# A change to a kernel

A Trainium2 kernel in raw Bass. Each change is traced through the code before it is run; then its result is given, and at the end why.

## The inputs

From the reference program:

~~~python
D_MODEL = 1024
BATCH = 1
SEQ = 256
DEPTH = 2
CHUNK = 64
PLE_DIM = 256
N_A = DEPTH // 2
N_B = DEPTH - N_A
POOL_WINDOWS = (2, 4, 8, 16)
N_POOL_GROUPS = len(POOL_WINDOWS)
POOL_GROUP_DIM = D_MODEL // N_POOL_GROUPS
POOL_WMAX = max(POOL_WINDOWS)
SB_HEADS = 16
SB_HEAD_DIM = D_MODEL // SB_HEADS
SB_SCALE = SB_HEAD_DIM ** -0.5
Q_BLOCK = 128
EPS = 1e-6
MLA_HEADS = 8
MLA_NOPE = 64
MLA_ROPE = 32
MLA_V = 64
MLA_QK = MLA_NOPE + MLA_ROPE
MLA_Q_RANK = 256
MLA_KV_RANK = 128
ROPE_THETA = 10000.0
MOBA_HEADS = 8
MOBA_HEAD_DIM = 64
MOBA_W = MOBA_HEADS * MOBA_HEAD_DIM
MOBA_BLOCK = 256
MOBA_TOPK = 3
MOBA_Q_CHUNK = 16
S5_GROUP = 16
S5_GROUPS = D_MODEL // S5_GROUP
S5_STATE = 64
S5_CHUNK = 128
DT_MIN = 1e-3
DT_MAX = 1e-1
D_FF = 4 * D_MODEL
N_EVEN = (DEPTH + 1) // 2
N_ODD = DEPTH // 2
IN_SIZES = [MLA_Q_RANK, MLA_KV_RANK, MLA_ROPE, MOBA_W, MOBA_W, MOBA_W]
IN_COLS = sum(IN_SIZES)
IN_SPLITS = [int(v) for v in np.cumsum(IN_SIZES)[:-1]]
def setup_inputs(seed=0):
    out = dict(first_inputs(seed))
    for name, value in second_inputs(seed + 1).items():
        if name != "x":
            out[name + "_2"] = value
    return out
def setup_inputs(seed=0):
    import zlib
    import numpy as np
    out = dict(_drawn_inputs(seed))
    spreads = {}
    factors = {'a_norm': 2.715,
     'a_scale': 3.822,
     'kv_norm': 5.144,
     'k_norm': 8.0,
     'b_norm': 5.034,
     'b_q_norm': 8.0,
     'mix_norm_g_2': 6.69,
     'g_cq_2': 8.0,
     'g_ckv_2': 8.0,
     'g_qn_mla_2': 8.0,
     'g_kn_mla_2': 8.0,
     'g_qn_moba_2': 8.0,
     'g_kn_moba_2': 8.0,
     'lam_re_2': 64.0,
     'lam_im_2': 34.816,
     'log_dt_2': 39.88,
     'b_re_2': 46.808,
     'b_im_2': 50.288,
     'c_re_2': 48.664,
     'c_im_2': 51.8,
     'ffn_norm_g_2': 8.0}
    for name, (base, spread) in spreads.items():
        noise = np.random.default_rng([zlib.crc32(name.encode()), seed]).standard_normal(out[name].shape)
        drawn = base * np.exp(spread * noise) if base else spread * noise
        out[name] = __import__('jax').numpy.asarray(drawn.astype(out[name].dtype))
    for name, factor in factors.items():
        out[name] = (out[name] * factor).astype(out[name].dtype)
    return out
~~~

## The kernel

This version passes the check below. Parts that the changes do not touch are left out, as marked.

~~~python
from contextlib import ExitStack
import concourse.bass as bass
from concourse import mybir
F32 = mybir.dt.float32
BF16 = mybir.dt.bfloat16
F32R = mybir.dt.float32r
ALU = mybir.AluOpType
ACT = mybir.ActivationFunctionType
AX_X = mybir.AxisListType.X
P = 128
S, D = 256, 1024
NT = S // P
KC = D // P
# ... lines 14 to 18 left out
NH = 16
HD = 64
MH, MQK, MNOPE, MROPE = 8, 96, 64, 32
G, GI, GP = 64, 16, 64
GH, GQ = 2, 32
L = 8
NC = S // L
# ... lines 26 to 28 left out
QS = (0, 2, 1, 3)
OUT_PIECES = ((0, 0, 512), (0, 512, 1024), (1, 0, 512), (1, 512, 1024))
IN_MLP, TURNS_IN_MLP = FC - 2, FC - 3
FS = tuple(2 * QS[m % 4] + m // 4 for m in range(FC))
UG_BLOCKS = (0, 2, 1, 3)
# ... lines 34 to 40 stand in the diff
WARM, HOLD = 9, 5
KEEP = (0, 3, 12, 5)
SPLIT = ("u", "za", "a_out", "gate0", "k", "v", "q", "zb", "b_out", "gate1", "wc", "wq", "wk", "wv", "w_o",
         "val", "gate", "f1", "f2")
VEC_ROWS = {"a_norm": 8, "a_scale": 8, "kv_norm": 8, "b_norm": 8, "mix0": 8, "ffn0": 8, "mix1": 8, "ffn1": 8,
# ... lines 46 to 72 left out
    half = MROPE // 2
# ... lines 74 to 85 left out
class Units:
    def __init__(self):
        self.at, self.bank, self.before, self.by, self.count = {}, [], [], [], []
        self.last, self.turn, self.banks, self.high = {}, 0, list(range(8)), {}
    def add(self, name, freed_by, bank=None):
        if freed_by == "av":
            self.high[name] = len(self.high) + 1
            freed_by = "v"
        if bank is None:
            bank = self.banks[self.turn % len(self.banks)]
            self.turn += 1
        q = len(self.bank)
        assert name not in self.at, name
        self.at[name] = q
        self.bank.append(bank)
        self.before.append(self.last.get(bank))
        self.by.append(freed_by)
        self.count.append(self.by.count(freed_by))
        self.last[bank] = q
    def done(self, name):
        return self.at[name] + 1
    def emptied(self, name):
        return self.count[self.at[name]]
# ... lines 109 to 112 left out
def gemm(u, stage, blocks, freed_by):
    for nb in range(blocks):
        for t in range(NT):
            u.add((stage, nb, t), freed_by)
def turned(u, stage, n=4):
    for k in range(n):
        u.add(("T", stage, k), "va"[k % 2])
def turned_in_two(u, stage, units=range(4)):
    for k in units:
        u.add(("T", stage, k), "av")
def rolled(u, stage, following, freed_by):
    for nb in range(2):
        if nb:
            turned_in_two(u, following, (0, 1))
        for t in range(NT):
            u.add((stage, nb, t), freed_by)
    if following[0] != "ffn":
        turned_in_two(u, following, (2, 3))
def plan():
# ... lines 132 to 140 left out
    gemm(u, "mixed", 2, "v")
    for nb in range(2):
        for t in range(NT):
            u.add(("ple0", nb, t), "a")
        if nb == 0:
            turned_in_two(u, "mixed")
# ... lines 147 to 181 stand in the diff
    u.add(("T", "c", 1), "v")
    gemm(u, "wq", 1, "a")
    gemm(u, "uq", 2, "a")
    gemm(u, "ukv", 2, "a")
    gemm(u, "wk", 1, "a")
# ... lines 187 to 190 left out
    u.banks, u.turn = [4, 5, 6, 7], 0
# ... lines 192 to 205 left out
    u.banks, u.turn = list(range(8)), 0
# ... lines 207 to 244 left out
    u.banks, u.turn = [4, 5, 6, 7], 2
# ... lines 246 to 267 left out
    u.banks, u.turn = list(range(8)), 4
def loads(w):
# ... lines 270 to 272 left out
    a_in, a_out, w_kv, b_in, b_out = w["a_w_in"][0], w["a_w_out"][0], w["w_kv"], w["b_w_in"][0], w["b_w_out"][0]
    def add(name, parts, reader):
        out.append((name, parts, reader))
    def two(name, a, base, unit):
        for nb in range(2):
# ... lines 278 to 285 left out
    for nb in range(2):
# ... lines 287 to 301 left out
    for half in range(2):
# ... lines 303 to 316 left out
def program(nc, w, out):
# ... lines 318 to 321 left out
    done = u.done
# ... lines 323 to 328 left out
        for half in range(2 if name in order or name[0] == "readout" else 1):
# ... lines 330 to 336 left out
    with ExitStack() as ctx:
        def sb(name, shape, dt=F32):
            return ctx.enter_context(nc.sbuf_tensor(name, shape, dt))
        def sem(name):
            return ctx.enter_context(nc.semaphore(name))
        bank_all = ctx.enter_context(nc.psum_tensor("bank", [P, 8 * 512], F32))
# ... lines 343 to 357 stand in the diff
        whi = sb("whi", [P, PARTS, BLK // 2], F32R)
        wlo = sb("wlo", [P, PARTS, BLK // 2], F32R)
        spare = nc.alloc_sbuf_tensor_at("spare", [P, 2, PARTS, BLK // 2], F32, offset=split_at)
        sig = sb("sig", [P, 2, 512])
        pT = sb("pT", [P, 2, 2, S])
        tneg_r = nc.alloc_sbuf_tensor_at("tneg_r", [P, P], F32R, offset=nc.sbuf_base)
# ... lines 364 to 367 left out
        allneg = sb("allneg", [P, P])
# ... lines 369 to 413 left out
        ple_landed, lam_landed = sem("ple_landed"), sem("lam_landed")
        high_made, low_made, high_turned, inv_ready, gelu_high, relu_ready, first_used, exps_ready = (
# ... lines 416 to 418 left out
        sp_high, sp_low = sem("sp_high"), sem("sp_low")
        diag_ready, z_ready, abs_ready, oz_high, oz_ready = (
            sem(n) for n in ("diag_ready", "z_ready", "abs_ready", "oz_high", "oz_ready"))
# ... lines 422 to 434 left out
        def weights(name, k, n, at=0):
            return ring[:, slot[name], at:at + k * n].rearrange("p (k n) -> p k n", k=k)
        def tok(at, n=D):
            return work[:, at:at + NT * n].rearrange("p (t n) -> p t n", t=NT)
        def bank(name):
            return ps[u.bank[u.at[name]]]
        def bank_pair(stage, c):
            at = 512 * u.bank[u.at[stage, 2 * c]]
            return bank_all[:, at:at + 1024].rearrange("p (b n) -> p b n", b=2)[:, :, 0:384]
        ident, tneg = const("ident"), const("tneg")
        q_tok, k_tok, v_tok, z_tok = (tok(2048 * n) for n in range(4))
        u_tok = q_tok
        zT = work[:, 6144:8192].rearrange("p (c s) -> p c s", c=KC)
        oz = h[:, :, :].rearrange("p t n -> p (t n)").rearrange("p (c s) -> p c s", c=KC)
        diag, neg_rows = sig[:, 0, 0:S].rearrange("p (t n) -> p t n", t=NT), sig[:, 1, 0:S]
        p_tok = work[:, 8192:9216].rearrange("p (l t n) -> p l t n", l=2, t=NT)
        pl_tok = (aux[:, 0:2048].rearrange("p (t n) -> p t n", t=NT), q_tok)
        pools = aux[:, 2048:2048 + NPOOL].rearrange("p (g n) -> p g n", g=4)
# ... lines 453 to 459 stand in the diff
        pooledT = work[:, 2048:4096].rearrange("p (c s) -> p c s", c=KC)
        cT = aux[:, 3200:3968].rearrange("p (c s) -> p c s", c=3)
        turned_qk = {"moba": (sig[:, :, :].rearrange("p b (c s) -> p (b c) s", s=S),
                              pT[:, :, :, :].rearrange("p l c s -> p (l c) s")), "mla": (qT, kT)}
        ropes = aux[:, 2048:3072].rearrange("p (n t h c) -> p n t h c", n=4, t=NT, h=MH)
        probs = aux[:, 3200:4352].rearrange("p (b n) -> p b n", b=3)
# ... lines 466 to 498 left out
        def _(sp):
            def toep_in(part, pairs=(0, 1)):
# ... lines 501 to 507 left out
                for pair in pairs:
                    for s in range(4):
                        rows = bass.AP(tensor=w["scratch_taps"].tensor, ap=[[1024, GI], [64, L], [1, 512]],
                                       offset=((2 * part + pair) * P + 32 * s) * 1024 + 64)
                        if part or pair:
                            sp.wait_ge(toep_landed[s], 16 * (2 * part + pair))
                        sp.dma_start(spare[:, pair, toep_slot[part], 512 * s:512 * s + 512], rows)\
                            .then_inc(toep_landed[s], 16)
            first = blocks[0][1][0][1]
            sp.dma_start(x[:, :, 0:512], w["x"].rearrange("b (t p) n -> p (b t) n", p=P)[:, :, 0:512])\
                .then_inc(x_half_landed[0], 16)
            for kk in range(4):
                sp.dma_start(ring[:, 0, 512 * kk:512 * kk + 512], first[:, kk]).then_inc(piece_landed[kk], 16)
# ... lines 521 to 528 left out
            def ple_in(l):
                sp.dma_start(ple_rows[:, :, :], w["ple_w"][l].rearrange("(k p) n -> p k n", p=P)).then_inc(ple_landed, 16)
            for n, (name, parts, _) in enumerate(blocks):
# ... lines 532 to 535 left out
                if name == ("k", 0):
                    sp.wait_ge(pe_done, done(("ple0", 1, 1)))
                    ple_in(1)
                if name == ("readout", 1):
# ... lines 540 to 542 left out
                    for t in range(NT):
                        for nb in range(2):
                            sp.wait_ge(dve_emptied, u.emptied(("acc", 0, 2 * t + nb)))
# ... lines 546 to 550 left out
                if name in order:
                    (_, src), = parts
                    k, width = src.shape[1] // 2, src.shape[2]
                    for half in range(2):
                        if n >= RING:
# ... lines 556 to 559 left out
                            else:
                                sp.wait_ge(pe_done, done(reader))
# ... lines 562 to 564 left out
                        if n == 2 and half == 0:
                            sp.dma_start(cst[:, P:], w["tables"][:, P:]).then_inc(tables_landed, 16)
                            sp.dma_start(aux[:, 2048:2048 + NPOOL], w["pools"]).then_inc(pools_landed, 16)
# ... lines 568 to 571 left out
                if n >= RING:
# ... lines 573 to 575 left out
                    else:
                        sp.wait_ge(pe_done, done(reader))
                if name[0] == "readout":
                    for b in range(2):
                        sp.wait_ge(readout_stored[b], 32 * (name[1] + 1))
                    for q, (at, src) in enumerate(parts):
# ... lines 582 to 586 left out
                        if name[1] and q == 1:
                            sp.wait_ge(pe_done, done(("inject", 3)))
# ... lines 589 to 594 left out
                for at, src in parts:
                    rows, cols = src.shape[0], src.shape[1] * (src.shape[2] if len(src.shape) > 2 else 1)
# ... lines 597 to 601 left out
            for k, (t, c0, c1) in enumerate(OUT_PIECES):
                sp.wait_ge(dve_emptied, u.emptied(("acc", 1, k)))
# ... lines 604 to 606 left out
        def _(pe):
            def begin(name):
                before = u.before[u.at[name]]
                if before is not None and u.by[before] == "a":
                    pe.wait_ge(act_emptied, u.count[before])
                elif before is not None:
                    pe.wait_ge(dve_emptied, u.count[before])
                return bank(name)
            def emptied(name):
                if u.by[u.at[name]] == "a":
                    pe.wait_ge(act_emptied, u.emptied(name))
                else:
                    pe.wait_ge(dve_emptied, u.emptied(name))
            def weights_here(name, first=False):
                pe.wait_ge(block_landed[slot[name]][0], landed[name, 0] - (16 if first else 0))
                if name[0] == "readout":
                    pe.wait_ge(block_landed[slot[name]][1], landed[name, 1] - (16 if first else 0))
            def turn(stage, src, units=range(4), width=P, chunks=8, ready=None):
                for k in units:
                    b = begin(("T", stage, k))
                    if ready:
                        ready(k)
                    for cc in range(2):
                        c = 2 * k + cc
                        if c < chunks:
                            for t in range(NT):
                                last = pe.transpose(b[0:width, cc * S + t * P:cc * S + t * P + P],
                                                    src[:, t, c * width:(c + 1) * width], ident)
                    last.then_inc(pe_done, 1)
            def three(bank_cols, parts, at, w_high, w_low, first, last):
                high, low = parts
                pe.matmul(bank_cols, high[:, at[0], at[1]], w_high, start=first, stop=False)
                pe.matmul(bank_cols, high[:, at[0], at[1]], w_low, start=False, stop=False)
                return pe.matmul(bank_cols, low[:, at[0], at[1]], w_high, start=False, stop=last)
            def part_views(g, k, width):
                _, _, at = half_of(g)
# ... lines 643 to 655 stand in the diff
                                pe.wait_ge(low_made if kk == 3 else piece_low, half + 1 if kk == 3 else 3 * half + kk + 1)
                            if turned_by == "o1" and nb == 0 and t == 0 and k % 2 == 0:
                                pe.wait_ge(oz_ready, k // 2 + 1)
                            elif turned_by and nb == 0 and t == 0 and k % 2 == 0:
                                emptied(("T", turned_by, k // 2))
                            if gelus and t == 0 and k % 2 == 0:
                                pe.wait_ge(gelu_ready, k // 2 + 2 if k else 1)
                            if gelus and t == 0 and k == 1:
                                pe.wait_ge(gelu_ready, 2)
                            last = three(banks[t][:, 0:width], (hT_hi, hT_lo), (k, slice(t * P, t * P + P)),
                                         w_high[:, kk, :], w_low[:, kk, :], k == 0, k == KC - 1)
                        if half:
                            last.then_inc(pe_done, 1)
                            if amid and t == 0:
                                amid()
                        elif t:
                            last.then_inc(first_used, 1)
                        elif first:
                            first()
                    if between and half == 0:
                        between()
            def x_has(stage):
                return lambda k: emptied((stage, k // 2, 1))
# ... lines 679 to 693 left out
            for stage in ("u", "za"):
                for nb in range(2):
                    product(stage, nb, (stage, nb), turned_by="a" if stage == "u" else None, pieces=(stage, nb) == ("u", 0),
                            first=(lambda: turn("a", x, units=(2, 3), ready=x_landed)) if (stage, nb) == ("u", 0) else None)
# ... lines 698 to 718 left out
            for nb in range(2):
                for t in range(NT):
                    b = begin(("mixed", nb, t))
                    for g in (2 * nb, 2 * nb + 1):
                        emptied(("pool", g))
                        for k in range(2):
# ... lines 725 to 742 stand in the diff
                        lambda: turn(f"x{l}", x, units=(2, 3), ready=x_has(stage))), between=(
                        lambda: turn(following, x, units=(0, 1), ready=x_gated(4 * l))) if nb else None)
            for nb in range(2):
                for t in range(NT):
                    ple(0, nb, t)
# ... lines 748 to 756 left out
            def turned_product(name, between=None):
                banks = [begin((name, 0, n)) for n in range(2)]
                for half in range(2):
# ... lines 760 to 762 left out
                    for c in range(4):
# ... lines 764 to 766 left out
                        for kk in range(4):
                            k = 4 * half + kk
                            pe.matmul(to, w_high[:, kk, cols], hT_hi[:, k, :], start=k == 0 and at == 0, stop=False,
                                      skip_group_check=True)
                            pe.matmul(to, w_high[:, kk, cols], hT_lo[:, k, :], start=False, stop=False,
                                      skip_group_check=True)
                            last = pe.matmul(to, w_low[:, kk, cols], hT_hi[:, k, :], start=False, stop=k == KC - 1,
                                             skip_group_check=True)
                        if half and c % 2:
                            last.then_inc(pe_done, 1)
                        elif half == 0 and c == 3:
                            last.then_inc(first_used, 1)
                    if between and half == 0:
                        between()
# ... lines 781 to 795 stand in the diff
                rows = [slice(HD * odd, HD * odd + HD) for odd in range(2)]
                emptied(("T", "q", c // 2))
                emptied(("T", "k", c // 2))
                for b, r in zip(pair, rows):
                    pe.matmul(b[:, 0:S], kT[r, c, 0:P], qT[r, c, :], start=True, stop=False, skip_group_check=True)
                for b, r in zip(pair, rows):
                    pe.matmul(b[:, S:S + P], kT[r, c, P:S], qT[r, c, P:S], start=False, stop=False,
                              skip_group_check=True)
                for b in pair:
# ... lines 805 to 826 stand in the diff
                    n = 2 * c + odd
                    sides.append((b[HD * odd:HD * odd + HD, at:at + S], v_tok[:, :, n * HD:(n + 1) * HD], sticks[:, n % 4, :]))
                for o, vh, a in sides:
                    pe.matmul(o, vh[:, 0, :], a[:, 0:S], start=True, stop=False, skip_group_check=True)
                for o, vh, a in sides:
# ... lines 832 to 850 stand in the diff
                                                        ready=lambda k: emptied(("wc", 0, 1))))
            weights_here("lowrank")
            wuq = weights("lowrank", 2, 768)
            for nb in range(2):
                for t in range(NT):
                    b = begin(("uq", nb, t))
# ... lines 857 to 869 left out
            def soft_turns(k):
                turn("qmla", qm, units=(k,), width=MQK, ready=lambda k: pe.wait_ge(heads_normed, 6))
                turn("kmla", km, units=(k,), width=MQK, ready=lambda k: pe.wait_ge(heads_normed, 7))
# ... lines 873 to 876 left out
            def score_masks(i, b):
                pe.matmul(b[:, 0:P], bf[:, 0, :], bf[:, 2, :], start=False, stop=False, skip_group_check=True)
                pe.matmul(b[:, S:S + P], bf[:, 0, :], bf[:, 2, :], start=False, stop=True,
                          skip_group_check=True).then_inc(pe_done, 1)
            def mla_scores(i):
# ... lines 882 to 886 left out
                pe.matmul(b[:, P:P + S], tq[0:MQK, i, P:S], tk[0:MQK, i, :], start=False, stop=False,
                          skip_group_check=True)
                score_masks(i, b)
            def moba_scores(i):
                pair = [begin(("scores", i + odd)) for odd in range(2)]
                rows = [slice(HD * odd, HD * odd + HD) for odd in range(2)]
# ... lines 893 to 920 left out
            for i in range(2 * MH + AHEAD + 1):
# ... lines 922 to 931 left out
                if i in MOBA_TURNS:
                    name, k = MOBA_TURNS[i]
                    turn(name, qb if name == "qmoba" else kb, units=(k,),
                         ready=lambda k: pe.wait_ge(heads_normed, 5 if name == "qmoba" else 8))
# ... lines 936 to 939 left out
            def hidden(layer, i, ready):
                name = ("f1", layer, i)
                banks = [begin((name, 0, n)) for n in range(HID_BANKS[layer])]
                for half in range(2):
# ... lines 944 to 946 left out
                    for c in range(4):
# ... lines 948 to 950 left out
                        for kk in range(4):
# ... lines 952 to 954 left out
                            if HID_BANKS[layer] == 4:
                                pe.matmul(b[:, :], w_high[:, kk, cols], hT[:, :, k, :], start=k == 0, stop=False,
                                          skip_group_check=True)
                            else:
                                pe.matmul(b[:, at:at + S], w_high[:, kk, cols], hT_hi[:, k, :],
                                          start=k == 0 and at == 0, stop=False, skip_group_check=True)
                                pe.matmul(b[:, at:at + S], w_high[:, kk, cols], hT_lo[:, k, :], start=False, stop=False,
                                          skip_group_check=True)
# ... lines 963 to 1140 left out
        def _(act):
# ... lines 1142 to 1146 left out
            def filled(name):
                act.wait_ge(pe_done, done(name))
                return bank(name)
# ... lines 1150 to 1175 left out
            def fill(g):
# ... lines 1177 to 1190 left out
                if name[0] in gained:
                    for kk in range(4):
                        n = slice(512 * kk, 512 * kk + 512)
                        ins = act.activation(whi[at][:, n], ring[:, slot[name], cols][:, n], ACT.Copy,
                                             scale=gain(gained[name[0]], 4 * (g % 2) + kk))
# ... lines 1196 to 1198 left out
            def refill(name, half):
                g = 2 * order[name] + half + PARTS
                if g < 2 * len(split_names):
                    fill(g)
# ... lines 1203 to 1211 left out
            def tokens_out(stage, nb, dst, m=None, func=ACT.Copy, width=512):
                for t in range(NT):
                    copy_out((stage, nb, t), dst[:, t, nb * width:(nb + 1) * width], bank((stage, nb, t))[:, 0:width],
                             1.0 if m is None else rstd[:, m, t:t + 1], func)
# ... lines 1216 to 1218 left out
            act.wait_ge(dve_emptied, u.emptied("vec"))
# ... lines 1220 to 1233 left out
            for nb in range(2):
                refill(("u", nb), 0)
                if nb == 0:
                    act.wait_ge(lam_landed, 16)
                    act.activation(lam[:, 22, :], lam[:, 2, :], ACT.Exp).then_inc(dt_ready, 1)
                    root(0)
                if nb:
                    act.wait_ge(zr_ready, 1)
                    act.activation(lam[:, 5, :], lam[:, 3, :], ACT.Exp).then_inc(exp_ready, 1)
                    act.activation(fade8[:, :], lam[:, 3, :], ACT.Exp, scale=float(L)).then_inc(exp_ready, 1)
# ... lines 1244 to 1269 left out
            def gate(name):
# ... lines 1271 to 1275 left out
                act.activation(sig[:, n % 2, :], b[:, :], ACT.Sigmoid).then_inc(act_emptied, 1)
# ... lines 1277 to 1298 left out
            def silu_of_z(n):
                act.wait_ge(dve_emptied, u.emptied((("zb", n // 2), 0, n % 2)))
                zv = zT[:, 2 * n:2 * n + 2, :]
                act.activation(zv, zv, ACT.Silu).then_inc(z_ready, 1)
# ... lines 1303 to 1305 left out
            refill(("zb", 0), 1)
            refill(("zb", 1), 0)
            turned_out("q", [(qT, "q_norm", True)])
            refill(("zb", 1), 1)
# ... lines 1310 to 1344 stand in the diff
            refill(("b_out", 0), 1)
            turned_high("x1", None, (0, 1))
            refill(("b_out", 1), 0)
            refill(("b_out", 1), 1)
            turned_high("x1", None, (2, 3))
# ... lines 1350 to 1372 left out
            for nb in range(2):
                for t in range(NT):
# ... lines 1375 to 1378 left out
                    act.activation(vm[:, t, 256 * nb:256 * nb + 256].rearrange("p (h n) -> p h n", h=4), v[:, :, MNOPE:P],
                                   ACT.Copy, scale=lowr[:, 2 + t:3 + t]).then_inc(act_emptied, 1)
# ... lines 1381 to 1389 left out
            for i in range(2 * MH):
                b = filled(("scores", i))
                act.wait_ge(max_ready, i + 1)
                if i >= 3:
                    act.wait_ge(pe_done, done(("probsT", i - 3)))
# ... lines 1395 to 1397 left out
                act.activation(probs[:, i % 3, P:384], b[:, P:384], ACT.Exp, bias=nmax[:, n, head, 1:2],
                               accum_out=den[:, n, head, 1:2]).then_inc(act_emptied, 1)
                if i in (1, 2):
                    turned_out("qmla", [(turned_qk["mla"][0], "qn_mla", True)], units=(1 + i,), width=MQK)
                if i in MOBA_TURNS:
                    name, k = MOBA_TURNS[i]
                    turned_out(name, [(turned_qk["moba"][name == "kmoba"], "qn_moba" if name == "qmoba" else "kn_moba", True)],
                               units=(k,))
# ... lines 1406 to 1411 left out
            def hidden_high(layer, n):
# ... lines 1413 to 1415 left out
                for k in range(2):
                    if HID_BANKS[layer] == 4:
                        act.wait_ge(hid_made, 2 * (FB * layer + n) + k + 1)
                    else:
                        act.wait_ge(dve_emptied, u.emptied((("f1", layer, n), 0, k)))
# ... lines 1421 to 1520 left out
        def _(dve):
# ... lines 1522 to 1526 left out
            def filled(name):
                dve.wait_ge(pe_done, done(name))
                return bank(name)
            def emptied(name):
                dve.wait_ge(act_emptied, u.emptied(name))
# ... lines 1532 to 1566 left out
            def refill(name, half):
                g = 2 * order[name] + half + PARTS
                if g < 2 * len(split_names):
                    fill(g)
# ... lines 1571 to 1578 left out
            def refills(*names):
                for name in names:
                    refill(name, 0)
                    refill(name, 1)
# ... lines 1583 to 1741 left out
            def s5_taps(f):
                for half in range(GH):
                    b = filled(("taps", f, half))
                    pair = f // 2
# ... lines 1746 to 1758 left out
            dve.tensor_copy(vcols[:, :], b[:, 0:NVEC]).then_inc(dve_emptied, 1)
            dve.wait_ge(dve_emptied, 1)
# ... lines 1761 to 1770 left out
            for name, scale in (("q_norm", HD ** -0.5), ("qn_moba", HD ** -0.5), ("qn_mla", MQK ** -0.5)):
                dve.tensor_scalar(gain(name), gain(name), scale, None, ALU.mult).then_inc(gains_ready, 1)
# ... lines 1773 to 1785 left out
            dve.tensor_copy(tneg_r[:, :], tneg).then_inc(masks_ready, 1)
            for nb in range(2):
                for t in range(NT):
                    b = filled(("mixed", nb, t))
                    emptied(("za", nb, t))
                    dve.tensor_tensor(h[:, t, nb * 512:(nb + 1) * 512], b[:, :], z_tok[:, t, nb * 512:(nb + 1) * 512],
                                      ALU.mult).then_inc(dve_emptied, 1)
# ... lines 1793 to 1799 left out
            def gate_in(name, t, nb, other, free):
# ... lines 1801 to 1805 left out
                if free:
                    ins.then_inc(dve_emptied, 1)
                    dve.wait_ge(dve_emptied, u.emptied(free))
# ... lines 1809 to 1841 left out
            def half_scale(tokens, nb):
                qh, _, n = half_heads(tokens, nb)
                dve.wait_ge(headr_ready, headnorms[0])
                dve.tensor_tensor(qh, qh, rsh[:, n].rearrange("p (t h) -> p t h", t=NT).unsqueeze(3)
                                  .broadcast_to([P, NT, NH // 2, HD]), ALU.mult).then_inc(heads_normed, 1)
# ... lines 1847 to 1852 left out
            emptied(("k", 1, 1))
            half_means(k_tok, 1)
            refill(("q", 0), 0)
            half_scale(k_tok, 1)
            dve.wait_ge(rstd_ready, 2)
# ... lines 1858 to 1865 stand in the diff
            half_scale(q_tok, 0)
# ... lines 1867 to 1872 stand in the diff
            def z_out(n):
                if n == 0:
                    dve.wait_ge(dve_emptied, u.emptied("rows"))
                b = filled((("zb", n // 2), 0, n % 2))
                dve.scalar_tensor_tensor(out=zT[:, 2 * n:2 * n + 2, :], in0=b[:, :].rearrange("p (c s) -> p c s", c=2),
                                         scalar=-1.0, in1=neg_rows.unsqueeze(1).broadcast_to([P, 2, S]),
                                         op0=ALU.mult, op1=ALU.mult).then_inc(dve_emptied, 1)
            z_out(0)
            z_out(1)
            refill(("zb", 0), 1)
            refill(("zb", 1), 0)
            turned_out("q", [(qT, "q_norm", True)])
# ... lines 1885 to 1922 stand in the diff
            for t in range(NT):
                add_to_x("b_out", 0, 0, t)
            refill(("b_out", 0), 1)
            turned_low("x1", None, (0, 1))
            add_to_x("b_out", 1, 1, 0)
# ... lines 1928 to 2013 left out
            def soft_out(m):
# ... lines 2015 to 2019 left out
                dve.tensor_tensor(h[:, :, 256 * m:256 * m + 256].rearrange("p t (n d) -> p n t d", d=HD),
                                  b[:, :].rearrange("p (n t d) -> p n t d", n=4, t=NT),
                                  rd.unsqueeze(3).broadcast_to([P, 4, NT, HD]), ALU.mult).then_inc(dve_emptied, 1)
# ... lines 2023 to 2271 left out
~~~

## The check

Each version is built for the chip and then run in the instruction-level simulator with its race detector on. The run must end, and the outputs must be finite and agree with the reference within bounds. A version can fail by a data race, a semaphore race, a deadlock, NaN or inf, wrong values, a read of memory that it has not written, or a refusal by the build. The simulator fills memory that was never written with NaN and refuses most reads of bytes that still belong to an earlier tile.

## Change 1, to the kernel above

~~~diff
--- before.py
+++ after.py
@@ -34,7 +34,8 @@
 AHEAD = 3
 MOBA_TURNS = {4: ("qmoba", 0), 5: ("qmoba", 1), 6: ("kmoba", 0), 7: ("kmoba", 1)}
 BIG = -1.0e30
-LAG = 2
+PAIR_BANKS = (0, 4, 2)
+PLE_STEPS = {2: 7, 4: 6, 6: 7}
 HID_BANKS = (2, 2)
 LATE_TURN = 1
 REACH = 144
@@ -147,35 +148,47 @@
     rolled(u, "a_out", "x0", "v")
     rolled(u, "gate0", "kv", "a")
     gemm(u, "k", 2, "a")
-    for t in range(NT):
-        u.add(("q", 0, t), "a")
+    gemm(u, "q", 2, "a")
     u.add("rows", "v")
-    for t in range(NT):
-        u.add(("q", 1, t), "a")
     turned(u, "k")
-    gemm(u, ("zb", 0), 1, "v")
+    for n in range(2):
+        u.add((("zb", 0), 0, n), "v", bank=6 + n)
     for k in range(4):
         u.add(("T", "q", k), "va"[k % 2], bank=2 + k)
     for n in range(2):
-        u.add((("zb", 1), 0, n), "v", bank=6 + n)
+        u.add((("zb", 1), 0, n), "v", bank=n)
+    def logits(c):
+        for odd in range(2):
+            u.add(("logits", 2 * c + odd), "", bank=PAIR_BANKS[c % 3] + odd)
+    def sums(c):
+        for odd in range(2):
+            u.add(("loga", 2 * c + odd), "a", bank=PAIR_BANKS[c % 3] + odd)
+    def values(c):
+        if c % 2:
+            u.add(("stick_out", c // 2), "v", bank=6 + c // 2 % 2)
+    logits(0)
+    for t in range(NT):
+        u.add(("v", 0, t), "a", bank=6 + t)
+    logits(1)
+    sums(0)
+    logits(2)
+    for t in range(NT):
+        u.add(("v", 1, t), "a", bank=6 + t)
+    for i in range(1, NH // 2):
+        if i + 2 < NH // 2:
+            logits(i + 2)
+        sums(i)
+        if i in PLE_STEPS:
+            u.add(("ple1", (i - 1) // 4, (i - 1) // 2 % 2), "v", bank=PLE_STEPS[i])
+        values(i - 1)
+    values(NH // 2 - 1)
+    u.add(("ple1", 1, 1), "a", bank=6)
     for nb in range(2):
+        if nb:
+            turned_in_two(u, "x1", (0, 1))
         for t in range(NT):
-            u.add(("v", nb, t), "a", bank=2 + 4 * nb + t)
-    for j in range(NH // 2 + LAG + 1):
-        for i in (2 * j, 2 * j + 1):
-            if i < NH:
-                u.add(("logits", i), "", bank=i % 6)
-        if j == LAG:
-            for n in range(3):
-                u.add(("ple1", n // NT, n % NT), "v", bank=6 + n % 2)
-        for i in (2 * (j - LAG), 2 * (j - LAG) + 1):
-            if 0 <= i < NH:
-                u.add(("loga", i), "a", bank=i % 6)
-        for i in (2 * (j - LAG - 1), 2 * (j - LAG) - 1):
-            if i >= 0 and i % 4 == 3:
-                u.add(("stick_out", i // 4), "v", bank=6 + i // 4 % 2)
-    u.add(("ple1", 1, 1), "a", bank=5)
-    rolled(u, "b_out", "x1", "v")
+            u.add(("b_out", nb, t), "v", **({} if nb else {"bank": 2 + t}))
+    turned_in_two(u, "x1", (2, 3))
     rolled(u, "gate1", "mix0", "a")
     gemm(u, "wc", 1, "a")
     u.add(("T", "c", 0), "v")
@@ -343,15 +356,15 @@
         ps = [bank_all[:, 512 * i:512 * i + 512] for i in range(8)]
         x = sb("x", [P, NT, D])
         h = sb("h", [P, NT, D])
-        sp_hi = nc.alloc_sbuf_tensor_at("sp_hi", [P, 4, 384], F32R, offset=nc.sbuf_base)
-        sp_lo = nc.alloc_sbuf_tensor_at("sp_lo", [P, 4, 384], F32R, offset=nc.sbuf_base + 4 * KC * S)
         hT = sb("hT", [P, 2, KC, S], F32R)
         hT_hi, hT_lo = hT[:, 0], hT[:, 1]
         ple_rows = nc.alloc_sbuf_tensor_at("ple_rows", [P, 2, D], F32, offset=nc.sbuf_base)
         xg_at = nc.alloc_sbuf_tensor_at("xg_at", [P, 8 * S], F32, offset=nc.sbuf_base)
         hidT_hi = sb("hidT_hi", [P, 4, S], F32R)
         hidT_lo = sb("hidT_lo", [P, 4, S], F32R)
+        sp_hi = nc.alloc_sbuf_tensor_at("sp_hi", [P, 4, 384], F32R, offset=nc.sbuf_base + 4 * 2048)
         work = sb("work", [P, 12288])
+        sp_lo = nc.alloc_sbuf_tensor_at("sp_lo", [P, 4, 384], F32R, offset=nc.sbuf_base + 4 * 1536)
         aux = sb("aux", [P, 5504])
         ring = sb("ring", [P, RING, BLK])
         split_at = nc.sbuf_base
@@ -453,7 +466,7 @@
         qT = work[:, 8192:10240].rearrange("p (c s) -> p c s", c=KC)
         kT = work[:, 10240:12288].rearrange("p (c s) -> p c s", c=KC)
         squares = aux[:, 0:2048]
-        logs, sps, sticks = (aux[:, 1536 * n:1536 * n + 1536].rearrange("p (b n) -> p b n", b=4) for n in range(3))
+        logs, sticks = (aux[:, 1536 * n:1536 * n + 1536].rearrange("p (b n) -> p b n", b=4) for n in (0, 2))
         qm, km = tok(0, MH * MQK), tok(1536, MH * MQK)
         vm, qb, kb, vb = (tok(3072 + 1024 * n, 512) for n in range(4))
         cbuf = tok(7168, 416)
@@ -643,13 +656,15 @@
                 return (v[at].rearrange("p (k n) -> p k n", n=width) for v in (whi, wlo))
             def product(stage, nb, name, width=512, turned_by=None, gelus=False, between=None, first=None, pieces=False,
                         amid=None):
-                banks = [begin((stage, nb, t)) for t in range(NT)]
+                banks = {}
                 for half in range(2):
                     g = 2 * order[name] + half
                     w_high, w_low = part_views(g, 4, width)
                     if not pieces:
                         pe.wait_ge(low_made, g + 1)
                     for t in range(NT):
+                        if half == 0:
+                            banks[t] = begin((stage, nb, t))
                         for kk in range(4):
                             k = 4 * half + kk
                             if pieces and t == 0:
@@ -725,18 +740,21 @@
                             last = pe.matmul(b[:, (g % 2) * S:(g % 2) * S + S], pooledT[:, 2 * g + k, t * P:(t + 1) * P],
                                              wg[:, g, k, :], start=(k == 0), stop=(k == 1))
                     last.then_inc(pe_done, 1)
-            def ple(l, nb, t):
-                b = begin((f"ple{l}", nb, t))
-                pe.wait_ge(ple_landed, 16 * (l + 1))
-                emptied(("pT", l))
-                for k in range(2):
+            def ple(l, nb, t, ks=(0, 1)):
+                b = bank((f"ple{l}", nb, t))
+                if 0 in ks:
+                    begin((f"ple{l}", nb, t))
+                    pe.wait_ge(ple_landed, 16 * (l + 1))
+                    emptied(("pT", l))
+                for k in ks:
                     last = pe.matmul(b[:, :], pT[:, l, k, t * P:(t + 1) * P],
                                      ple_rows[:, k, nb * 512:(nb + 1) * 512], start=(k == 0), stop=(k == 1))
-                last.then_inc(pe_done, 1)
-            def out_and_gate(l, stage, turned):
+                if 1 in ks:
+                    last.then_inc(pe_done, 1)
+            def out_and_gate(l, stage, turned, first=None, amid=None):
                 for nb in range(2):
-                    product(stage, nb, (stage, nb), turned_by=turned, between=(
-                        lambda: turn(f"x{l}", x, units=(0, 1), ready=x_has(stage))) if nb else None)
+                    product(stage, nb, (stage, nb), turned_by=turned, first=None if nb else first, between=(
+                        lambda: turn(f"x{l}", x, units=(0, 1), ready=x_has(stage))) if nb else amid)
                 following = ("kv", "mix0")[l]
                 for nb in range(2):
                     product(f"gate{l}", nb, (f"gate{l}", nb), turned_by=f"x{l}", first=None if nb else (
@@ -781,15 +799,13 @@
             for nb in range(2):
                 product("k", nb, ("k", nb), turned_by="kv", first=None if nb else (
                     lambda: turn("kv", x, units=(2, 3), ready=x_gated(0))))
-            product("q", 0, ("q", 0))
+            for nb in range(2):
+                product("q", nb, ("q", nb))
             rows_of_rstd()
-            product("q", 1, ("q", 1))
             turn("k", k_tok, ready=lambda k: pe.wait_ge(heads_normed, 1 + k // 2))
             turned_product(("zb", 0))
             turned_product(("zb", 1),
                            between=lambda: turn("q", q_tok, ready=lambda k: pe.wait_ge(heads_normed, 3 + k // 2)))
-            for nb in range(2):
-                product("v", nb, ("v", nb))
             pe.wait_ge(masks_ready, 5)
             def stick_logits(c):
                 pair = [begin(("logits", 2 * c + odd)) for odd in range(2)]
@@ -805,22 +821,28 @@
                     pe.matmul(b[:, 0:P], bf[:, 0, :], bf[:, 1, :], start=False, stop=False, skip_group_check=True)
                     pe.matmul(b[:, S:S + P], bf[:, 0, :], bf[:, 1, :], start=False, stop=False,
                               skip_group_check=True).then_inc(pe_done, 1)
-            def stick_logs(n):
-                b = bank(("loga", n))
-                pe.wait_ge(sp_ready, n // 2 + 1)
-                pe.matmul(b[:, P:S], allneg[:, :], sps[:, n % 4, S:S + P], start=False, stop=False,
-                          skip_group_check=True)
-                pe.wait_ge(sp_high, n // 2 + 1)
-                pe.matmul(b[:, 0:384], tneg_r[:, :], sp_hi[:, n % 4, :], start=False, stop=False, skip_group_check=True)
-                pe.wait_ge(sp_low, n // 2 + 1)
-                pe.matmul(b[:, 0:384], tneg_r[:, :], sp_lo[:, n % 4, :], start=False, stop=True,
-                          skip_group_check=True).then_inc(pe_done, 1)
+            def stick_sums(c):
+                pair = [bank(("loga", 2 * c + odd)) for odd in range(2)]
+                at = 2 * (c % 2)
+                pe.wait_ge(sp_ready, c + 1)
+                for odd, b in enumerate(pair):
+                    pe.matmul(b[:, P:S], allneg[:, :], logs[:, at + odd, S:S + P], start=False, stop=False,
+                              skip_group_check=True)
+                pe.wait_ge(sp_high, c + 1)
+                for odd, b in enumerate(pair):
+                    pe.matmul(b[:, 0:384], tneg_r[:, :], sp_hi[:, at + odd, :], start=False, stop=False,
+                              skip_group_check=True)
+            def stick_sums_low(c):
+                pe.wait_ge(sp_low, c + 1)
+                for odd in range(2):
+                    b = bank(("loga", 2 * c + odd))
+                    pe.matmul(b[:, 0:384], tneg_r[:, :], sp_lo[:, 2 * (c % 2) + odd, :], start=False, stop=True,
+                              skip_group_check=True).then_inc(pe_done, 1)
             def stick_values(c):
                 name = ("stick_out", c // 2)
                 b = begin(name) if c % 2 == 0 else bank(name)
                 at = S * (c % 2)
-                if c < 2:
-                    emptied(("v", 1, 1))
+                emptied(("v", c // 4, 1))
                 emptied(("loga", 2 * c + 1))
                 sides = []
                 for odd in range(2):
@@ -832,19 +854,26 @@
                     last = pe.matmul(o[:, P:S], vh[:, 1, :], a[:, S:384], start=False, stop=True, skip_group_check=True)
                 if c % 2:
                     last.then_inc(pe_done, 1)
-            for j in range(NH // 2 + LAG + 1):
-                if j < NH // 2:
-                    stick_logits(j)
-                if j == LAG:
-                    for n in range(3):
-                        ple(1, n // NT, n % NT)
-                for i in (2 * (j - LAG), 2 * (j - LAG) + 1):
-                    if 0 <= i < NH:
-                        stick_logs(i)
-                if j > LAG:
-                    stick_values(j - LAG - 1)
-            ple(1, 1, 1)
-            out_and_gate(1, "b_out", "o1")
+            def sums_behind_logits(i):
+                stick_sums(i)
+                if i + 2 < NH // 2:
+                    stick_logits(i + 2)
+                stick_sums_low(i)
+            product("v", 0, ("v", 0), between=lambda: stick_logits(0))
+            stick_logits(1)
+            product("v", 1, ("v", 1), between=lambda: sums_behind_logits(0))
+            for i in range(1, NH // 2 - 1):
+                sums_behind_logits(i)
+                ple(1, (i - 1) // 4, (i - 1) // 2 % 2, ks=((i - 1) % 2,))
+                stick_values(i - 1)
+            def last_sums():
+                stick_sums(NH // 2 - 1)
+                stick_sums_low(NH // 2 - 1)
+                stick_values(NH // 2 - 2)
+            def last_values():
+                stick_values(NH // 2 - 1)
+                ple(1, 1, 1)
+            out_and_gate(1, "b_out", "o1", first=last_sums, amid=last_values)
             product("wc", 0, "wc", width=416, turned_by="mix0",
                     first=lambda: turn("mix0", x, units=(2, 3), ready=x_gated(4)))
             product("wq", 0, "wq", between=lambda: turn("c", cbuf, units=range(2), chunks=3,
@@ -1310,35 +1339,46 @@
             silu_of_z(2)
             silu_of_z(3)
             act.preload_act_table_set("natural_log_exp_and_others")
-            for nb in range(2):
-                refill(("v", nb), 0)
-                tokens_out("v", nb, v_tok, 1)
-                if nb == 0:
-                    refill(("v", 0), 1)
+            def pair_of(j):
+                return slice(2 * (j % 2), 2 * (j % 2) + 2)
+            def stick_abs(j):
+                filled(("logits", 2 * j + 1))
+                if j >= 2:
+                    act.wait_ge(sp_low, j - 1)
+                act.activation(logs[:, pair_of(j), :], bank_pair("logits", j), ACT.Abs).then_inc(abs_ready, 1)
+            def stick_logarithms(j):
+                a = logs[:, pair_of(j), :]
+                act.wait_ge(abs_ready, j + 1)
+                act.activation(a, a, ACT.Exp, scale=-1.0).then_inc(exps_ready, 1)
+                act.wait_ge(exps_ready, j + 1)
+                act.activation(a, a, ACT.Ln, bias=1.0).then_inc(logs_ready, 1)
+            def stick_exp(c):
+                filled(("loga", 2 * c + 1))
+                act.activation(sticks[:, pair_of(c), :], bank_pair("loga", c), ACT.Exp).then_inc(act_emptied, 2)
             def oz_split(m):
                 act.wait_ge(dve_emptied, u.emptied(("stick_out", m)))
                 act.activation(hT_hi[:, 2 * m:2 * m + 2, :], oz[:, 2 * m:2 * m + 2, :], ACT.Copy).then_inc(oz_high, 1)
-            for j in range(NH // 2 + LAG):
-                two = slice(2 * (j % 2), 2 * (j % 2) + 2)
-                if j < NH // 2:
-                    filled(("logits", 2 * j + 1))
-                    if j >= 2:
-                        act.wait_ge(sp_ready, j - 1)
-                    act.activation(logs[:, two, :], bank_pair("logits", j), ACT.Abs).then_inc(abs_ready, 1)
-                    act.wait_ge(abs_ready, j + 1)
-                    act.activation(logs[:, two, :], logs[:, two, :], ACT.Exp, scale=-1.0).then_inc(exps_ready, 1)
-                if j >= LAG:
-                    c = j - LAG
-                    filled(("loga", 2 * c + 1))
-                    act.activation(sticks[:, 2 * (c % 2):2 * (c % 2) + 2, :], bank_pair("loga", c), ACT.Exp)\
-                        .then_inc(act_emptied, 2)
-                if j < NH // 2:
-                    act.wait_ge(exps_ready, j + 1)
-                    act.activation(logs[:, two, :], logs[:, two, :], ACT.Ln, bias=1.0).then_inc(logs_ready, 1)
-                else:
-                    oz_split(j - NH // 2)
+            refill(("v", 0), 0)
+            stick_abs(0)
+            stick_logarithms(0)
+            tokens_out("v", 0, v_tok, 1)
+            refill(("v", 0), 1)
+            stick_abs(1)
+            stick_logarithms(1)
+            refill(("v", 1), 0)
+            stick_exp(0)
+            stick_abs(2)
+            stick_logarithms(2)
+            tokens_out("v", 1, v_tok, 1)
+            for i in range(1, NH // 2):
+                if i + 2 < NH // 2:
+                    stick_abs(i + 2)
+                stick_exp(i)
+                if i + 2 < NH // 2:
+                    stick_logarithms(i + 2)
+                if i in (3, 5, 7):
+                    oz_split((i - 3) // 2)
             copy_out(("ple1", 1, 1), pl_tok[1][:, 1, 512:D])
-            oz_split(2)
             oz_split(3)
             refill(("v", 1), 1)
             refill(("b_out", 0), 0)
@@ -1858,8 +1898,6 @@
             for t in range(NT):
                 dve.tensor_scalar(diag[:, t, :], ident, rstd[:, 1, t:t + 1], None, ALU.mult).then_inc(diag_ready, 1)
             refill(("q", 0), 1)
-            b = filled("rows")
-            dve.tensor_copy(neg_rows, b[:, 0:S]).then_inc(dve_emptied, 1)
             emptied(("q", 0, 1))
             half_means(q_tok, 0)
             refill(("q", 1), 0)
@@ -1867,6 +1905,8 @@
             refill(("q", 1), 1)
             emptied(("q", 1, 1))
             half_means(q_tok, 1)
+            b = filled("rows")
+            dve.tensor_copy(neg_rows, b[:, 0:S]).then_inc(dve_emptied, 1)
             turned_out("k", [(kT, "k_norm", True)])
             refill(("zb", 0), 0)
             half_scale(q_tok, 1)
@@ -1885,38 +1925,51 @@
             z_out(2)
             z_out(3)
             refill(("zb", 1), 1)
-            refills(("v", 0))
-            refill(("v", 1), 0)
+            refill(("v", 0), 0)
+            def softplus(j):
+                two = slice(2 * (j % 2), 2 * (j % 2) + 2)
+                dve.wait_ge(logs_ready, j + 1)
+                dve.scalar_tensor_tensor(out=logs[:, two, :], in0=bank_pair("logits", j), scalar=0.0,
+                                         in1=logs[:, two, :], op0=ALU.max, op1=ALU.add).then_inc(sp_ready, 1)
+                if j >= 2:
+                    dve.wait_ge(pe_done, done(("loga", 2 * j - 3)))
+                dve.wait_ge(sp_ready, j + 1)
+                dve.tensor_copy(sp_hi[:, two, :], logs[:, two, :]).then_inc(sp_high, 1)
+                dve.wait_ge(sp_high, j + 1)
+                dve.tensor_tensor(sp_lo[:, two, :], logs[:, two, :], sp_hi[:, two, :],
+                                  ALU.subtract).then_inc(sp_low, 1)
+            def ple_out(nb, t):
+                b = filled(("ple1", nb, t))
+                dve.tensor_copy(pl_tok[1][:, t, 512 * nb:512 * nb + 512], b[:, :]).then_inc(dve_emptied, 1)
+            def gated(m):
+                b = filled(("stick_out", m))
+                dve.wait_ge(z_ready, m + 1)
+                dve.tensor_tensor(oz[:, 2 * m:2 * m + 2, :], b[:, :].rearrange("p (c s) -> p c s", c=2),
+                                  zT[:, 2 * m:2 * m + 2, :], ALU.mult).then_inc(dve_emptied, 1)
             def oz_low(m):
                 c = slice(2 * m, 2 * m + 2)
                 dve.wait_ge(oz_high, m + 1)
                 dve.tensor_tensor(hT_lo[:, c, :], oz[:, c, :], hT_hi[:, c, :], ALU.subtract).then_inc(oz_ready, 1)
-            for j in range(NH // 2 + LAG + 1):
-                for n in ((0,), (1, 2), ())[min(j, 2)]:
-                    nb, t = divmod(n, NT)
-                    b = filled(("ple1", nb, t))
-                    dve.tensor_copy(pl_tok[1][:, t, 512 * nb:512 * nb + 512], b[:, :]).then_inc(dve_emptied, 1)
-                if j < NH // 2:
-                    two = slice(2 * (j % 2), 2 * (j % 2) + 2)
-                    dve.wait_ge(logs_ready, j + 1)
-                    if j >= 2:
-                        dve.wait_ge(pe_done, done(("loga", 2 * j - 3)))
-                    dve.scalar_tensor_tensor(out=sps[:, two, :], in0=bank_pair("logits", j), scalar=0.0,
-                                             in1=logs[:, two, :], op0=ALU.max, op1=ALU.add).then_inc(sp_ready, 1)
-                    dve.wait_ge(sp_ready, j + 1)
-                    dve.tensor_copy(sp_hi[:, two, :], sps[:, two, :]).then_inc(sp_high, 1)
-                    dve.wait_ge(sp_high, j + 1)
-                    dve.tensor_tensor(sp_lo[:, two, :], sps[:, two, :], sp_hi[:, two, :],
-                                      ALU.subtract).then_inc(sp_low, 1)
-                if j > LAG + 1 and (j - LAG) % 2 == 0:
-                    k = (j - LAG - 2) // 2
-                    b = filled(("stick_out", k))
-                    dve.wait_ge(z_ready, k + 1)
-                    dve.tensor_tensor(oz[:, 2 * k:2 * k + 2, :], b[:, :].rearrange("p (c s) -> p c s", c=2),
-                                      zT[:, 2 * k:2 * k + 2, :], ALU.mult).then_inc(dve_emptied, 1)
-                if j >= NH // 2 and j < NH // 2 + LAG:
-                    oz_low(j - NH // 2)
+            softplus(0)
+            refill(("v", 0), 1)
+            softplus(1)
+            refill(("v", 1), 0)
+            softplus(2)
+            softplus(3)
+            ple_out(0, 0)
+            gated(0)
+            softplus(4)
+            softplus(5)
+            ple_out(0, 1)
+            gated(1)
+            oz_low(0)
+            softplus(6)
+            softplus(7)
+            oz_low(1)
+            ple_out(1, 0)
+            gated(2)
             oz_low(2)
+            gated(3)
             oz_low(3)
             refill(("v", 1), 1)
             refill(("b_out", 0), 0)
~~~

### Trace

1. The diff, hunk by hunk.
- Constants: `LAG` goes; `PAIR_BANKS = (0, 4, 2)` and `PLE_STEPS` arrive.
- `plan()`: both q blocks precede `rows`; zb0 takes banks 6/7, zb1 0/1, v 6/7. Logits and loga pairs sit on banks 0/1, 4/5, 2/3; ple1 and stick_out on 6/7, b_out block 0 on 2/3.
- SBUF: `sp_hi` moves onto work columns 2048 to 3583, `sp_lo` onto aux 1536 to 3071; `sps` goes and softplus writes `logs`.
- `product`: `begin` is called lazily per t.
- PE: `ple` can be halved; `out_and_gate` gains `first`/`amid`; `stick_sums`, `stick_sums_low` and `sums_behind_logits` replace `stick_logs`; the v products get `between` hooks.
- ACT: `stick_abs`, `stick_logarithms`, `stick_exp`, in a new order with the v copies.
- DVE: `rows` copy moved later; `softplus`, `ple_out`, `gated` reordered.

2. `rows` and q. The plan gives q (4 units), `rows`, T k. PE runs `product("q", 0)`, `product("q", 1)`, `rows_of_rstd()`, `turn("k")`. DVE copies `rows` just before `turned_out("k")`. Both counts keep plan order, and `z_out(0)` still waits for `u.emptied("rows")`. Closed.

3. New SBUF places. Work 2048 to 3583 is `k_tok`. Its last printed reader is the T k transpose. kT, made from it, feeds the logits by way of `emptied(("T", "k", ...))`, and softplus(0) follows the logits through `logs_ready`. v_tok starts at 4096, clear of `sp_hi`. `sp_lo` takes exactly the columns that `sps` had. `logs` (0 to 1535) and `sticks` (3072 to 4607) do not meet it. hT is now free of `sp_hi`, which the v products need since they still read hT while the sticks run.

4. Is `logs` overwritten while PE still reads it? Abs(2) rewrites pair 0. It waits for `filled(("logits", 5))` and for `sp_low` 1. PE issues `stick_sums(0)` before `stick_logits(2)`, and the Trainium skill's TensorE page states that matmuls start and complete in program order, so the allneg reads are over. For j=6 the same holds with stick_sums(4) ahead of logits(6). Softplus(j) rewrites `sp_hi` and `sp_lo` after `done(("loga", 2*j-3))`, the second bank of pair j-2. The pairing holds as long as the `done` numbers are right, which needs the next step.

5. `pe_done` is one counter, and `done(name)` is the plan index plus one, so PE's increments must follow the plan. The loop first, at i=1. The plan gives logits(3), sums(1). PE gives `stick_sums(1)` (no increment), `stick_logits(3)` (two increments), `stick_sums_low(1)` (two). They match. At i=2 the plan adds ple1(0,0), then stick_out 0 through values(1). PE gives ple k=1 with its increment, then stick_values(1) with its own. They match. At i=6: logits done, ple1(1,0), stick_out 2. PE finishes (1,0) with k=1 and then stick_values(5). They match too. At i=7: loga 14/15, stick_out 3, ple1(1,1), then b_out. PE runs last_sums and last_values inside b_out block 0, before its half 1 increments. The plan has that order.

6. Now the prologue. The plan after v block 0 reads:
`logits(1)` / `sums(0)` / `logits(2)` / v block 1.
Let B be `pe_done` after v block 0. Then logits 2,3 are B+1, B+2; loga 0,1 are B+3, B+4; logits 4,5 are B+5, B+6; v(1,0), v(1,1) are B+7, B+8.
PE runs `stick_logits(1)`, then `product("v", 1, ..., between=lambda: sums_behind_logits(0))`. After half 0 that hook runs `stick_sums(0)` without an increment, `stick_logits(2)` with increments to B+3 and B+4, then `stick_sums_low(0)` with increments to B+5 and B+6. Here the plan and the program disagree: B+4 is reached when logits 5 is complete, while the low matmuls of pair 0 are still to be issued.

7. Who waits for B+4? `stick_exp(0)` does `filled(("loga", 1))`, that is `pe_done >= B+4`, and then reads `bank_pair("loga", 0)`, banks 0/1. Meanwhile PE, after its wait for `sp_low` 1, issues matmuls with `b[:, 0:384]` into banks 0/1. Does another wait on ACT cover those matmuls? Ahead of `stick_exp(0)` stand `stick_abs(1)` (needs logits 3, B+2), `stick_logarithms(1)` and `refill("v", 1), 0`. The body of `fill` is left out, but the half it recycles is v block 1's half 0, whose products precede the hook. `stick_abs(2)`, which waits for B+6, comes after the exp. Nor does PE wait for ACT before `stick_sums_low(0)`: its only wait is `sp_low`, from DVE. So neither direction is ordered.

8. Softplus(2) also waits for `done(("loga", 1))`, B+4. It first needs `logs_ready` 3, behind Abs(2), which waits for B+6, and that is after the low matmuls of pair 0. So the DVE rewrite of `sp_hi` and `sp_lo` is ordered regardless, and the damage is confined to the ACT read.

9. Remaining bank reuse. Logits(3) on 0/1 waits for loga 0/1 by `act_emptied`; logits(1) on 4/5 waits for T q 2/3; logits(5) on 2/3 for loga 4/5. Bank 6 runs v(1,0), stick_out 0, ple(0,1), stick_out 2, ple(1,1), and bank 7 runs v(1,1), ple(0,0), stick_out 1, ple(1,0), stick_out 3. PE begins each only after the earlier holder was filled. DVE empties in the order ple 00, gated 0, ple 01, gated 1, ple 10, gated 2, gated 3, as the plan counts. ACT empties v0, loga 0/1, v1, loga 2/3 and on, also as planned.

10. Could a deadlock come earlier? PE's `stick_sums(0)` needs softplus(0), which needs ACT's abs and logarithms of 0, which need logits 0, issued in v block 0's hook. At PE i=3, ple(0,1) needs gated(0), which DVE runs after softplus(3). No cycle shows in the printed lines.

11. Weighing. The one fault is certain in structure: ACT's exp over banks 0/1 is released by the completion of logits 5, and the low matmuls into the same banks come later with nothing between them. The PSUM page of the Trainium skill makes a TensorE write beside a ScalarE read in one bank and quadrant a collision. Wrong sticks for heads 0 and 1 could follow, but the unordered pair is met first. The forecast is a data race on PSUM banks 0/1.

Verdict before the run: it fails with a data race (chance of passing: 4 in 100).

### Result

The version failed with a data race.

~~~text
PsumBankConflict: PSUM bank conflict (core 0): Activation READ(bank) and the earlier PE WRITE(bank) both use PSUM bank 0, partitions 0-31, and nothing orders them: the earlier instruction is PE instruction #1030 and engine Activation is only synchronized with PE instructions through #1029.
Prior Instruction I-1615 :  PE Matmult wait:S[sp_low]>=1 out=[dt.float32@bank_set:[[4096, 128], [1, 384]]] in=[dt.float32r@sp_lo_52_set:[[1536, 128], [1, 384]], dt.float32r@tneg_r_54_set:[[128, 128], [1, 128]]] start_tensor_calc=False stop_tensor_calc=True tile_size=(128, 128) tile_position=(0, 0)  update:S[pe_done]++1
Current Instruction I-6517 : ACT Activation out=[dt.float32@aux_set+3072:[[5504, 128], [1, 768]]] in=[dt.float32@bank_set:[[4096, 128], [512, 2], [1, 384]], 0, 1, 0] func=ActivationFunctionType.Exp  update:S[act_emptied]+=2
~~~

## Trying a fix

Steps 6 and 7 found it: PE #1030, I-1615, the low matmul into bank 0, is unordered with I-6517, `stick_exp(0)`, synchronized only through #1029. The plan must place `logits(2)` before `sums(0)`, as its loop already does; moving PE's matmuls would undo the intended overlap.

~~~diff
--- before.py
+++ after.py
@@ -171,6 +171,6 @@
         u.add(("v", 0, t), "a", bank=6 + t)
     logits(1)
+    logits(2)
     sums(0)
-    logits(2)
     for t in range(NT):
         u.add(("v", 1, t), "a", bank=6 + t)
~~~

With step 6's B, logits 4 and 5 become B+3 and B+4 and loga 0 and 1 become B+5 and B+6, PE's own order. The exp then waits for both low matmuls. Bank chains and `act_emptied` counts stay, since the swapped units use different banks and logits carry no emptying count. No wait cycle appears: the low matmuls need only softplus(0). Left-out readers of the moved `sp_hi` and `sp_lo` places remain the main risk. Chance of passing: 85 in 100.

The patched version passed the check.

The run confirms the new numbering in the simulator; the patched version was not run on a chip. The patch cures the fault: `stick_exp(0)` now waits for B+6, the last low matmul of pair 0. PE's order is untouched, so the low matmuls of pair 0 still stand behind `logits(2)`, as the change set out. The own wait of `stick_abs(2)` falls from B+6 to B+4, still behind the `logs` reads of `stick_sums(0)`, but ACT reaches it only after the wait of `stick_exp(0)` for B+6. No other printed place needs mending.

## Why change 1 failed

The deciding rule comes from the code: `done(name)` is the plan index plus one, so a wait by name stands for that unit only where PE raises `pe_done` in plan order. Before the change both loops over `j` put the logits ahead of the `loga` pair, and each `stick_logs` raised the count on its own low matmul.

The Trainium skill's PSUM page makes a TensorE write beside a ScalarE read in one bank and quadrant a collision with error status and mostly wrong read data, so a run on a chip could end in that error or with wrong values; the exp could also miss the low terms. Not run.

The trace in hindsight. The trace's forecast was right, and by the real cause. Step 6 decided it by counting, and step 7 named the reader and the banks. Step 7 leaned on the left-out body of `fill` for `refill(("v", 1), 0)`; the message settles that, since it finds no order between the two instructions. Step 8's limit on the DVE side holds for the failing version, where Abs(2) needs B+6; in the patched version the own wait of Abs(2) is for B+4, but it stands behind the wait of `stick_exp(0)` for B+6, and softplus(2) is also held by its own wait for `done(("loga", 1))`, now B+6. The trace named no second fault, and the patched version's pass bears out its finding of no deadlock in step 10.

To carry over. Where one semaphore's wait values are computed from a planned list, and a change reorders the list or the instructions that raise the semaphore, number the increments one by one against the list. Where they disagree, look for a wait that is released before the work it names, or one that cannot be met. Include the prologue trips written outside the loop, since the loop may agree while they do not.
